# A change to a kernel

A Trainium2 kernel in raw Bass. Each change is traced through the code before it is run; then its result is given, and at the end why.

## The inputs

From the reference program:

~~~python
D_MODEL = 1024
BATCH = 1
SEQ = 1024
DEPTH = 2
CHUNK = 64
EPS = 1e-6
NEG = -1e30
N_EVEN = (DEPTH + 1) // 2
N_ODD = DEPTH // 2
SSD_HEADS = 16
SSD_HEAD_DIM = 64
SSD_INNER = SSD_HEADS * SSD_HEAD_DIM
SSD_GROUPS = 2
SSD_HPG = SSD_HEADS // SSD_GROUPS
SSD_STATE = 128
SSD_GN = SSD_GROUPS * SSD_STATE
SSD_XBC = SSD_INNER + 2 * SSD_GN
SSD_CONV = 4
ML_HEADS = 4
ML_QK_DIM = 128
ML_V_DIM = 256
ML_QK = ML_HEADS * ML_QK_DIM
ML_INNER = ML_HEADS * ML_V_DIM
ML_CONV = 4
DA_HEADS = 8
DA_QK_DIM = 64
DA_V_DIM = 2 * DA_QK_DIM
DA_QK = DA_HEADS * 2 * DA_QK_DIM
DA_INNER = DA_HEADS * DA_V_DIM
Q_BLOCK = 128
ALIBI_SLOPES = tuple(2.0 ** (-8.0 * (h + 1) / DA_HEADS) for h in range(DA_HEADS))
AB_SIZES = (SSD_INNER, SSD_XBC, SSD_HEADS, ML_INNER, ML_QK, ML_QK, ML_INNER, ML_HEADS, ML_HEADS, ML_INNER)
AB_SPLITS = tuple(int(s) for s in np.cumsum(AB_SIZES)[:-1])
AB_COLS = int(sum(AB_SIZES))
AB_OUT = SSD_INNER + ML_INNER
C_COLS = int(sum(C_SIZES))
~~~

The reference program's inputs, by name, type and shape:

~~~text
x: float32 [1, 1024, 1024]
ab_norm_g: float32 [1, 1024]
ab_w_in: float32 [1, 1024, 6680]
ab_ssd_conv_w: float32 [1, 4, 1536]
ab_ssd_conv_b: float32 [1, 1536]
ab_dt_bias: float32 [1, 16]
ab_a_log: float32 [1, 16]
ab_d_skip: float32 [1, 16]
ab_ssd_norm_g: float32 [1, 1024]
ab_ml_conv_w: float32 [1, 4, 1024]
ab_ml_conv_b: float32 [1, 1024]
ab_i_bias: float32 [1, 4]
ab_f_bias: float32 [1, 4]
ab_ml_norm_g: float32 [1, 1024]
ab_w_out: float32 [1, 2048, 1024]
c_norm_g: float32 [1, 1024]
c_w_in: float32 [1, 1024, 4096]
c_lam_q1: float32 [1, 64]
c_lam_k1: float32 [1, 64]
c_lam_q2: float32 [1, 64]
c_lam_k2: float32 [1, 64]
c_subln_g: float32 [1, 128]
c_w_out: float32 [1, 1024, 1024]
final_norm_g: float32 [1024]
~~~

## The kernel

This version passes the check below. Parts that the changes do not touch are left out, as marked.

~~~python
from contextlib import ExitStack
import numpy as np
import concourse.bass as bass
from concourse import mybir
F32 = mybir.dt.float32
F32R = mybir.dt.float32r
BF16 = mybir.dt.bfloat16
ALU = mybir.AluOpType
ACT = mybir.ActivationFunctionType
AX = mybir.AxisListType
P = 128
SEQ = 1024
D = 1024
TILES = SEQ // P
KT = D // P
BLK = 512
EPS = 1e-6
MASKED = -1e30
SSD_HEADS, SSD_DIM, SSD_STATE, SSD_GROUPS = 16, 64, 128, 2
SSD_INNER = SSD_HEADS * SSD_DIM
SSD_XBC = SSD_INNER + 2 * SSD_GROUPS * SSD_STATE
ML_HEADS, ML_QK, ML_V = 4, 128, 256
ML_INNER = ML_HEADS * ML_V
CONV = 4
GATES = SSD_HEADS + 2 * ML_HEADS
DECAYS = SSD_HEADS + ML_HEADS
# ... lines 27 to 55 left out
    def sb(self, name, shape, dt=F32):
        return self.ctx.enter_context(self.nc.sbuf_tensor(f"{self.tag}_{name}", shape, dt))
    def ps(self, name, shape, dt=F32):
# ... lines 59 to 71 left out
                     pattern=[[-1, P]], channel_multiplier=1).then_inc(sem, 1)
PRODUCTS = {"1": ("B11", "11"), "2": ("B21", "12"), "3": ("B22", "s4"), "4": ("T4", "22"), "5": ("T1", "s1"),
            "6": ("T2", "s2"), "7": ("T3", "s3")}
# ... lines 75 to 82 stand in the diff
    nb = nf + nt
    HB, HK = BLK // 2, KT // 2
    kinds = "".join("f" * (n < nf) + "t" * (n < nt) for n in range(max(nf, nt)))
    number = [kinds[:n].count(kinds[n]) for n in range(nb)]
    tokens_upto = [kinds[:n].count("t") for n in range(nb)]
    after = lambda n, kind: n > 0 and kinds[n - 1] == kind
# ... lines 89 to 94 left out
    with ExitStack() as ctx:
# ... lines 96 to 101 left out
        b11, b12, b21, t2 = (m.sb(n, [P, HK, HB]) for n in ("b11", "b12", "b21", "t2"))
        b22 = [m.sb(f"b22{i}", [P, HK, HB]) for i in (0, 1)]
        out_raw = m.sb("out_raw", [P, 4, GAPS + SEQ])
        c_acc = [m.sb(f"c_acc{i}", [P, SEQ]) for i in (0, 1)]
        p1 = m.sb("p1", [P, 2, BLK])
        h_f = [m.sb(f"h_f{i}", [P, KT, P]) for i in (0, 1)]
        s1_f = [m.sb(f"s1_f{i}", [P, HK, P]) for i in (0, 1)]
# ... lines 109 to 115 stand in the diff
        x_in = [p1[:, :, :].rearrange("p a n -> p (a n)"), c_acc[0][:, :], c_acc[1][:, :],
                b22[1][:, :, :].rearrange("p a n -> p (a n)")]
        row_in = s1_f[0][:, 0, :]
# ... lines 119 to 124 stand in the diff
        g_st = [h_f[0][0:GATES, 4 * i:4 * i + 4, :].rearrange("p a b -> p (a b)") for i in (0, 1)]
        flat = lambda t: t[:, :, :].rearrange("p a b -> p (a b)")
        area_a, area_b, area_c, area_d = flat(h_f[1]), flat(s1_f[0]), flat(s1_f[1]), flat(h_f[0])
        per_gate = lambda a, o, w: a[:, o:o + TILES * w].rearrange("p (c g) -> p c g", g=w)
        raw = per_gate(area_a, 0, GATES)
        arg, narg, e, sg, s2 = (per_gate(area_a, 192 + 160 * i, DECAYS) for i in range(5))
        q, sp_, xg = (per_gate(area_b, 160 * i, DECAYS) for i in range(3))
# ... lines 132 to 137 stand in the diff
        table, g_rows = keep["table"], keep["rows"]
        pair = lambda s: [(bank[2 * j], bank[2 * j + 1]) for j in (s // 2 if s < F0 else (s - F0) % 4,)][0]
        t_bank = [[bank[4], bank[5]], [bank[6], bank[7]]]
        g_bank = [bank[6], bank[5]]
# ... lines 142 to 145 left out
        names = """rows_in x_landed0 x_landed1 x_landed2 x_landed3 b11_in b12_in b21_in b22_in0 b22_in1 g_landed ident_ok zeroed
                   rows_T cols_ok squared mean_ok rstd_ok diag_ok x_T d_h d_sum a_hi d_low
                   a_whi l_wlo d_sumw full a_p1 a_first d_out a_out a_tap tapped conv_ok silu_ok c_stored0 c_stored1
                   g_diff g_split g_split_lo g_full g_staged vec_in g_pe g_step g_exp
                   t_stored0 t_stored1 t_stored2 t_stored3 t_stored4 t_stored5 t_stored6 t_stored7""".split()
        S = {n: m.sem(n) for n in names}
        filled = lambda n, p, b: 2 * seq(n, p) + b + 1
        outs = lambda n, e, b: 14 * (n - 1) + 2 * e + b + 1
        C11, U2, U3, C22, U4, C21, C12 = range(7)
        LAST_READ = {"2": C11, "6": U2, "7": U3, "5": U4, "4": C21, "3": C12}
# ... lines 156 to 163 stand in the diff
        def _(sp):
            def load_x(t):
                if t >= XIN:
# ... lines 167 to 253 left out
        def _(gp):
            identity(gp, ident, S["ident_ok"], 2)
            gp.memset(keep["half"][:, :], -0.5).then_inc(S["zeroed"], 1)
            gp.memset(out_raw[:, :, 0:GAPS], 0.0).then_inc(S["zeroed"], 1)
            gp.memset(tri[:, :], 1.0).then_inc(S["zeroed"], 1)
# ... lines 259 to 261 left out
            def scale_of(t):
                r = rstd[:, t:t + 1]
                gp.wait_ge(S["squared"], t + 1)
                gp.tensor_scalar(r, sumsq[:, t:t + 1], 1.0 / D, EPS, ALU.mult, ALU.add).then_inc(S["mean_ok"], 1)
                gp.wait_ge(S["mean_ok"], t + 1)
                gp.tensor_tensor(r, r, half, ALU.pow).then_inc(S["rstd_ok"], 1)
# ... lines 268 to 273 left out
            def low_weights(s):
                n, p = step_at(s)
                gp.wait_ge(S["a_whi"], s + 1)
                gp.tensor_tensor(w_lo[s % SLOTS][:, :, :], operand(n, split_of(n, p))[:, :, :],
                                 w_hi[s % SLOTS][:, :, :].bitcast(F32), ALU.subtract).then_inc(S["l_wlo"], 1)
# ... lines 279 to 299 left out
        def _(act):
# ... lines 301 to 310 left out
            def high_late(t):
# ... lines 312 to 314 left out
                nc.scalar.copy(A["22"][0][:, :, ts], h_f[t % 2][:, HK:KT, :]).then_inc(S["a_hi"], 1)
# ... lines 316 to 347 left out
            def first_tap(n, f):
# ... lines 349 to 358 left out
                nc.scalar.activation(c_acc[f % 2][:, :], out_raw[:, f, 0:SEQ], ACT.Identity, scale=cols[:, i + KT:i + KT + 1],
                                     bias=cols[:, i + KT + CONV * FEAT_T:i + KT + CONV * FEAT_T + 1]).then_inc(S["a_tap"], 1)
# ... lines 361 to 369 left out
            def keep_gates(s):
                act.wait_ge(S["g_full"], s + 1)
                act.wait_ge(S["d_low"], 8 + 5 * 3)
                nc.scalar.copy(g_st[s], g_bank[s][0:GATES, :]).then_inc(S["g_staged"], 1)
# ... lines 374 to 407 left out
            def gate_exps(n):
                if n == 3:
                    act.wait_ge(S["g_step"], 5)
                    nc.scalar.activation(a_neg, vec_bc[:, GATES:], ACT.Exp).then_inc(S["g_exp"], 1)
                    nc.scalar.activation(e, narg, ACT.Exp).then_inc(S["g_exp"], 1)
                if n == 7:
                    act.wait_ge(S["g_step"], 23)
# ... lines 415 to 421 stand in the diff
                gate_exps(n)
                for k, p in enumerate(ORDER):
                    s = seq(n, p)
# ... lines 425 to 442 left out
        def _(dve):
# ... lines 444 to 463 left out
            def sums_of_tile(t):
# ... lines 465 to 470 left out
                dve.tensor_tensor(s1_f[t % 2][:, :, :], h21, h22, ALU.add).then_inc(S["d_sum"], 1)
                dve.wait_ge(S["d_sum"], 4 * u + 1)
                dve.tensor_tensor(h21, raw_11[:, :, ts], h21, ALU.subtract).then_inc(S["d_sum"], 1)
                dve.wait_ge(S["d_sum"], 4 * u + 2)
                dve.tensor_tensor(raw_11[:, :, ts], s1_f[t % 2][:, :, :], raw_11[:, :, ts], ALU.subtract).then_inc(S["d_sum"], 1)
                dve.wait_ge(S["d_sum"], 4 * u + 3)
                dve.tensor_tensor(raw_12[:, :, ts], raw_12[:, :, ts], raw_11[:, :, ts], ALU.subtract).then_inc(S["d_sum"], 1)
# ... lines 478 to 486 left out
            def sum_weights(n, o):
# ... lines 488 to 512 left out
                dve.tensor_tensor(into[:, :, :], x0[:, :, :], x1[:, :, :], ALU.subtract).then_inc(S["d_sumw"], 1)
            def quarters(n, e):
                p = "2675543"[e]
                for b in (0, 1):
# ... lines 517 to 536 left out
                    if e == C21:
                        dve.tensor_tensor(into, src, acc, ALU.subtract).then_inc(S["d_out"], 1)
                    else:
                        dve.tensor_tensor(into, acc, src, ALU.add).then_inc(S["d_out"], 1)
            def conv(n, f):
                i = 4 * number[n] + f
                acc = c_acc[f % 2][:, :]
                raw = lambda j: out_raw[:, f, j:j + SEQ]
# ... lines 545 to 551 left out
            steps = [0]
            def chain(ins):
                steps[0] += 1
                ins.then_inc(S["g_step"], 1)
                dve.wait_ge(S["g_step"], steps[0])
            fg = slice(SSD_HEADS, DECAYS)
            g_ps = {g: pair(st)[0] for st, g in borrowed.items()}
            arrived = lambda g: dve.wait_ge(S["g_pe"], 1 + list(G_FREE).index(g))
            def gate_inputs():
                arrived("raw")
                chain(dve.tensor_copy(vec_bc, g_ps["raw"][:, 256:256 + GATES + SSD_HEADS]))
                chain(dve.tensor_tensor(raw, g_ps["raw"][:, 0:TILES * GATES].rearrange("p (c g) -> p c g", g=GATES),
                                        mid(vec_bc[:, 0:GATES], TILES), ALU.add))
# ... lines 565 to 572 stand in the diff
                chain(dve.reciprocal(sg, q))
                chain(dve.tensor_tensor(sg, sg, e, ALU.mult))
                chain(dve.tensor_tensor(s2, sg, sg, ALU.mult))
                chain(dve.tensor_scalar(q, s2, 1.0 / 15, None, ALU.mult))
                for k in (13, 11, 9, 7, 5, 3):
                    chain(dve.scalar_tensor_tensor(out=q, in0=q, scalar=1.0 / k, in1=s2, op0=ALU.add, op1=ALU.mult))
                chain(dve.scalar_tensor_tensor(out=q, in0=q, scalar=1.0, in1=sg, op0=ALU.add, op1=ALU.mult))
# ... lines 580 to 584 left out
                assert steps[0] == G_NEEDS["sums"]
            def gate_sums():
                arrived("sums")
                chain(dve.tensor_copy(sg, g_ps["sums"][:, 0:TILES * DECAYS].rearrange("p (c h) -> p c h", h=DECAYS)))
                chain(dve.tensor_scalar(table[:, :, T_NACS:T_NACS + SSD_HEADS], sg[:, :, 0:SSD_HEADS], -1.0, None, ALU.mult))
                per_head = lambda t: t.rearrange("p (c h) -> p c h", h=ML_HEADS)
                chain(dve.tensor_tensor(per_head(u_tok), raw[:, :, SSD_HEADS:SSD_HEADS + ML_HEADS], sg[:, :, fg], ALU.subtract))
# ... lines 592 to 602 stand in the diff
                chain(dve.memset(m_prev_row, 0.0))
                chain(dve.tensor_copy(last_row, g_ps["ends"][0:1, 0:2 * CH]))
                assert steps[0] == G_FREE["ends"]
                by_head = lambda t, h: t.rearrange("p (c h) -> p h c", h=ML_HEADS)[:, h, :]
                for h in range(ML_HEADS):
                    chain(dve.tensor_tensor_scan(by_head(m_prev_row[:, ML_HEADS:], h), by_head(last_row[:, 0:CH], h),
# ... lines 609 to 622 left out
            dve.tensor_copy(cols[:, :], bank[3][:, 0:nrows]).then_inc(S["cols_ok"], 1)
            dve.wait_ge(S["cols_ok"], 1)
# ... lines 625 to 637 left out
            dve.tensor_tensor(g_raw[:, KT:, :], g_raw[:, HK:KT, :], g_raw[:, 0:HK, :], ALU.subtract).then_inc(S["g_diff"], 1)
            dve.wait_ge(S["g_diff"], 1)
            dve.tensor_copy(g_hi[:, :, :], g_raw[:, :, :]).then_inc(S["g_split"], 1)
            dve.wait_ge(S["g_split"], 1)
            dve.tensor_tensor(g_lo[:, :, :], g_raw[:, :, :], g_hi[:, :, :].bitcast(F32), ALU.subtract).then_inc(S["g_split_lo"], 1)
# ... lines 643 to 675 left out
        def _(pe):
            def transpose_tile(t):
                pe.wait_ge(S["diag_ok"], t + 1)
                if t == 1:
                    pe.wait_ge(S["cols_ok"], 1)
# ... lines 681 to 688 left out
            def product(n, p):
# ... lines 690 to 702 left out
                for b in (0, 1):
                    if F0 <= s < F0 + 4:
                        pe.wait_ge(S["a_first"], 2 * (s - F0) + b + 1)
                    if s >= F0 + 4:
# ... lines 707 to 711 left out
                        if b == 0 and s in borrowed:
                            pe.wait_ge(S["g_step"], G_FREE[borrowed[s]])
# ... lines 714 to 743 left out
            def gate_products(s, g):
# ... lines 745 to 747 left out
                if G_NEEDS[g]:
                    pe.wait_ge(S["g_step"], G_NEEDS[g])
                if g == "raw":
# ... lines 751 to 753 left out
                    pe.matmul(out[:, 256:256 + GATES + SSD_HEADS], ones_row, vec, start=True, stop=True)
                    for c in range(TILES):
                        mm = pe.transpose(out[:, c * GATES:(c + 1) * GATES], g_st[c // 4][:, (c % 4) * P:(c % 4 + 1) * P],
                                          ident[0:GATES, 0:GATES])
                elif g == "sums":
# ... lines 759 to 765 stand in the diff
                elif g == "starts":
                    mm = pe.transpose(out[0:CH, 0:1], m_prev_row[:, 0:CH], ident[0:1, 0:1])
                else:
                    pe.wait_ge(S["g_exp"], 5)
                    mm = pe.transpose(out[:, 0:CH], e_r, ident[0:CH, 0:CH])
                mm.then_inc(S["g_pe"], 1)
            transpose_tile(0)
            pe.wait_ge(S["rows_in"], 16 * len(rows))
            pe.wait_ge(S["ident_ok"], 2)
            pe.transpose(bank[3][:, 0:nrows], row_in[0:nrows, :], ident[0:nrows, 0:nrows]).then_inc(S["rows_T"], 1)
# ... lines 776 to 787 left out
def load_chunk(sp, chunk, feat, tok, n, par):
    t = bass.ds(n * P, P)
    landed = chunk["landed"][par]
    sp.dma_start(chunk["fe"][par][:, :, :], feat[:, :, t].rearrange("f p t -> p f t")).then_inc(landed, 16)
    sp.dma_start(chunk["gz"][par][:, :, :], tok[t, 0:3 * D].rearrange("p (k n) -> p k n", k=3)).then_inc(landed, 16)
# ... lines 793 to 799 left out
def scan_chunks(nc, keep, yT, feat, tok, chunk, w_out, w_ahead, load_consts):
# ... lines 801 to 803 left out
    with ExitStack() as ctx:
# ... lines 805 to 808 left out
        CH = TILES * ML_HEADS
# ... lines 810 to 814 left out
        b_tok = m.sb("b_tok", [P, SSD_GROUPS, SSD_STATE])
# ... lines 816 to 831 left out
        ssq = m.sb("ssq", [P, 6])
        rms = m.sb("rms", [P, 6])
        d_bc = m.sb("d_bc", [P, SSD_HEADS])
# ... lines 835 to 842 stand in the diff
                   d_meanm d_meany
                   l_xdt l_xe l_xd l_yd l_yz l_sdec l_rstdm l_rstdy""".split()
        S = {n: m.sem(n) for n in names}
# ... lines 846 to 865 left out
        def _(pe):
            pe.wait_ge(S["masks_ok"], 4)
            pe.wait_ge(S["const_in"], 16 * 3)
            pe.transpose(ps[:, 7, 0:AB_OUT_T], row_in[:, :], ident[0:AB_OUT_T, 0:AB_OUT_T]).then_inc(S["cols_T"], 1)
# ... lines 870 to 890 stand in the diff
                for k in range(8):
                    mm = pe.transpose(ps[:, k // 4, (k % 4) * P:(k % 4 + 1) * P], f[:, XS + k, :], ident[:, :])
                mm.then_inc(S["p_xT"], 1)
                pe.wait_ge(S["d_state"], n * 2)
                for k in range(2):
                    pe.transpose(ps[:, 3, k * P:(k + 1) * P], f[:, BT + k, :], ident[:, :])
# ... lines 897 to 903 stand in the diff
                for k in range(4):
                    pe.matmul(ps[:, 6, k * P:(k + 1) * P], g[0:CH, T_SEL + k:T_SEL + k + 1].broadcast_to([CH, P]), g_rows[0:CH, 0, :],
# ... lines 906 to 912 stand in the diff
                pe.wait_ge(S["a_dec"], n * 4 + 3)
                for k in range(4):
                    mm = pe.matmul(ps[:, 4, k * P:(k + 1) * P], f[:, KTL + k, :], f[:, QT + k, :], start=True, stop=True)
# ... lines 916 to 925 left out
            def outputs(n, par, prior):
                f = fe[par]
                pe.wait_ge(S["d_st"], n + 1)
                pe.wait_ge(S["d_qs"], n + 1)
                pe.wait_ge(S["d_cdec"], n + 1)
                pe.wait_ge(S["a_wm"], n + 1)
                pe.wait_ge(S["d_cmem"], n * 4)
                pe.wait_ge(S["a_dec"], n * 4 + 4)
                for h in range(ML_HEADS):
                    pe.matmul(ps[:, 4 + h, 0:VW], st[:, h, :], va[par][:, h, :], start=True, stop=False)
                    mm = pe.matmul(ps[:, 4 + h, 0:VW], qs[:, h, :], cmem[:, h, :], start=False, stop=True)
                    mm.then_inc(S["p_num"], 1)
                if behind_first(n):
                    turn(n - 1, 1)
                pe.wait_ge(S["d_kg"], n + 1)
                pe.wait_ge(S["d_btok"], n + 1)
                pe.wait_ge(S["d_wt"], n * 2 + 2)
                pe.wait_ge(S["d_state"], n * 2)
                for k in range(2):
                    mm = pe.matmul(ps[:, 2 + k, :], f[:, CT + k, :], state[:, k * 512:(k + 1) * 512], start=True, stop=True)
                    mm.then_inc(S["p_yoff"], 1)
                pe.wait_ge(S["l_xdt"], n + 1)
                pe.wait_ge(S["d_xtok"], n * 2 + 2)
                pe.wait_ge(S["d_yT"], n * 4)
                for h in range(SSD_HEADS):
                    mm = pe.matmul(ps[:, h // HG, (h % HG) * SSD_DIM:(h % HG + 1) * SSD_DIM], wt[:, h, :],
                                   xdt[:, h * SSD_DIM:(h + 1) * SSD_DIM], start=True, stop=True)
                    if h % HG == HG - 1:
                        mm.then_inc(S["p_ydiag"], 1)
                for h in range(ML_HEADS):
                    pe.wait_ge(S["d_h"], n * 4 + (h + 1))
                    mm = pe.matmul(ps[:, 4 + h, 0:VW], kg[:, h, :], va[par][:, h, :], start=True, stop=True)
                mm.then_inc(S["p_cmem"], 1)
                pe.wait_ge(S["l_xe"], n + 1)
                pe.wait_ge(S["d_t1"], n * 2 + 2)
                for k in range(2):
                    mm = pe.matmul(ps[:, 2 + k, :], b_tok[:, k, :], xe[:, k * 512:(k + 1) * 512], start=True, stop=True)
                mm.then_inc(S["p_state"], 1)
            weights(0, 0, 0)
            pe.wait_ge(S["zero_ok"], 2)
            pe.wait_ge(S["v_ones"], 2)
# ... lines 967 to 977 left out
        def _(act):
            def decays(n, first):
                if first:
                    act.wait_ge(S["g_ok"], n + 1)
                    act.wait_ge(S["d_wt"], n * 2)
                    act.wait_ge(S["d_eend"], n + 0)
                    act.wait_ge(S["l_xe"], n + 0)
                for q in (0, 1) if first else (2, 3):
                    act.wait_ge(S["p_acs"], n * 4 + (q + 1))
                    for k in range(4):
                        h = 4 * q + k
                        a = nc.scalar.activation(dec[:, h, :], ps[:, 4 + q % 2, k * P:(k + 1) * P], ACT.Exp,
                                                 bias=g[:, T_NACS + h:T_NACS + h + 1])
                    a.then_inc(S["a_dec"], 1)
# ... lines 992 to 1035 left out
        def _(gp):
            gp.memset(ident_bf[:, :], 0.0).then_inc(S["masks_ok"], 1)
            gp.memset(later[:, :], 0.0).then_inc(S["masks_ok"], 1)
            gp.wait_ge(S["masks_ok"], 2)
            gp.affine_select(out=ident_bf[:, :], in_=ident_bf[:, :], compare_op=ALU.not_equal, fill=1.0, base=0,
                             pattern=[[-1, P]], channel_multiplier=1).then_inc(S["masks_ok"], 1)
            gp.affine_select(out=later[:, :], in_=later[:, :], compare_op=ALU.is_ge, fill=MASKED,
                             base=0, pattern=[[1, P]], channel_multiplier=-1).then_inc(S["masks_ok"], 1)
            for v in va:
                gp.memset(v[:, :, ML_V:VW], 1.0).then_inc(S["v_ones"], 1)
            gp.memset(state[:, :], 0.0).then_inc(S["zero_ok"], 1)
            gp.memset(cmem[:, :, :], 0.0).then_inc(S["zero_ok"], 1)
            gp.wait_ge(S["zero_ok"], 2)
            gp.wait_ge(S["drow_ok"], 1)
            def body(n, par, prior):
                gp.wait_ge(S["d_xtok"], n * 2 + 2)
                gp.wait_ge(S["g_ok"], n + 1)
# ... lines 1053 to 1057 left out
                gp.tensor_tensor(hd(xe[:, :]), hd(xdt[:, :]),
                                 dec[:, :, P - 1:P].broadcast_to([P, SSD_HEADS, SSD_DIM]), ALU.mult).then_inc(S["l_xe"], 1)
# ... lines 1060 to 1065 left out
                gp.tensor_tensor(y[:, 0:D], y[:, 0:D], x_tok[:, :], ALU.add).then_inc(S["l_yd"], 1)
                gp.wait_ge(S["d_meanm"], n + 1)
                gp.tensor_tensor(rms[:, 2:6], rms[:, 2:6], half[:, 0:4], ALU.pow).then_inc(S["l_rstdm"], 1)
                gp.wait_ge(S["l_yd"], n + 1)
                gp.wait_ge(in_landed[par], prior * 48 + 48)
                gp.tensor_tensor(y[:, 0:D], y[:, 0:D], gz[par][:, 0, :], ALU.mult).then_inc(S["l_yz"], 1)
                gp.wait_ge(S["d_meany"], n + 1)
                gp.tensor_tensor(rms[:, 0:2], rms[:, 0:2], half[:, 0:2], ALU.pow).then_inc(S["l_rstdy"], 1)
            over(gp, 0, TILES, body)
        @block.vector
        def _(dve):
            dve.wait_ge(S["cols_T"], 1)
# ... lines 1078 to 1090 stand in the diff
                dve.wait_ge(S["l_yd"], n + 0)
                dve.wait_ge(S["l_xdt"], n + 0)
                for k in (0, 1):
                    dve.tensor_copy(x_tok[:, k * 512:(k + 1) * 512], ps[:, k, :]).then_inc(S["d_xtok"], 1)
                dve.wait_ge(S["p_bc"], n + 1)
                dve.tensor_copy(b_tok[:, :, :], ps[:, 3, 0:2 * P].rearrange("p (a t) -> p a t", a=2)).then_inc(S["d_btok"], 1)
# ... lines 1097 to 1103 left out
                dve.wait_ge(in_landed[par], prior * 48 + 48)
                dve.tensor_tensor(qs[:, :, :], fe[par][:, QT:QT + 4, :], b4(7), ALU.mult).then_inc(S["d_qs"], 1)
# ... lines 1106 to 1113 left out
                dve.tensor_tensor(e_end[:, :], dec[:, :, P - 1:P].rearrange("p h a -> p (h a)"),
                                  g[:, T_EACS:T_EACS + SSD_HEADS], ALU.mult).then_inc(S["d_eend"], 1)
# ... lines 1116 to 1127 left out
            def outputs(n, par, prior, next_tables=lambda: None):
# ... lines 1129 to 1134 left out
                dve.tensor_tensor(den2[:, :], den2[:, :], g[:, T_EMT:T_EMT + ML_HEADS], ALU.max).then_inc(S["d_den"], 1)
# ... lines 1136 to 1145 left out
                for k in (0, 1):
                    c = slice(k * 512, (k + 1) * 512)
                    dve.wait_ge(S["p_yoff"], n * 2 + (k + 1))
                    dve.tensor_tensor(hd(t1[:, c]), hd(ps[:, 2 + k, :]),
                                      last(g[:, T_EACS + HG * k:T_EACS + HG * (k + 1)], SSD_DIM), ALU.mult).then_inc(S["d_t1"], 1)
                for k in (0, 1):
# ... lines 1152 to 1154 left out
                    dve.tensor_tensor(y[:, c], ps[:, k, :], t1[:, c], ALU.add).then_inc(S["d_y"], 1)
                dve.wait_ge(S["a_sqm"], n * 4 + 4)
                dve.tensor_scalar(rms[:, 2:6], ssq[:, 2:6], 1.0 / ML_V, EPS, ALU.mult, ALU.add).then_inc(S["d_meanm"], 1)
                dve.wait_ge(S["p_cmem"], n + 1)
                for h in range(ML_HEADS):
                    dve.scalar_tensor_tensor(out=cmem[:, h, :], in0=cmem[:, h, :], scalar=c_dec[:, h:h + 1],
                                             in1=ps[:, 4 + h, 0:VW], op0=ALU.mult, op1=ALU.add).then_inc(S["d_cmem"], 1)
# ... lines 1162 to 1164 left out
                for k in (0, 1):
                    c = slice(k * 512, (k + 1) * 512)
                    dve.tensor_tensor(state[:, c], state[:, c], ps[:, 2 + k, :], ALU.add).then_inc(S["d_state"], 1)
                dve.wait_ge(S["l_rstdm"], n + 1)
                for h in range(ML_HEADS):
                    v = slice(h * ML_V, (h + 1) * ML_V)
                    yb = y[:, D + h * ML_V:D + (h + 1) * ML_V]
                    a = dve.scalar_tensor_tensor(out=yb, in0=yb, scalar=rms[:, 2 + h:3 + h], in1=gz[par][:, 1, v],
                                                 op0=ALU.mult, op1=ALU.mult)
                a.then_inc(S["d_yb"], 1)
# ... lines 1175 to 1185 stand in the diff
            ssd_means(TILES - 1)
            turn(TILES - 1, 0)
            turn(TILES - 1, 1)
def out_projection(nc, tag, yT, x, w_out, w_ahead, x1):
# ... lines 1190 to 1192 left out
    with ExitStack() as ctx:
# ... lines 1194 to 1201 left out
        ps = m.ps("ps", [P, 8, 512])
        S = {n: m.sem(n) for n in "a_yhi a_whi d_ylo d_wlo p_part d_x1 x_landed x1_stored".split()}
# ... lines 1204 to 1226 left out
        half = lambda t, c: t[:, 4 * (c % 2):4 * (c % 2) + 4, :, :]
        whole = lambda c: yT[:, 4 * (c % 2):4 * (c % 2) + 4, QT * (c // 2 % Q):QT * (c // 2 % Q) + QT, :]
        @block.scalar
        def _(act):
            for i in range(PIECES):
                if i >= 2:
                    act.wait_ge(S["p_part"], TILES * (i - 1))
                for c in (2 * i, 2 * i + 1):
                    nc.scalar.copy(half(y_hi[i % 2], c), whole(c)).then_inc(S["a_yhi"], 1)
# ... lines 1236 to 1239 left out
        def _(dve):
            def residual(j):
                dve.wait_ge(S["x_landed"], 16 * (j + 1))
                for t in range(TILES):
                    dve.wait_ge(S["p_part"], TILES * (Q * (j + 1) - 1) + t + 1)
                    dve.tensor_tensor(xr[:, t, :], ps[:, t, :], xr[:, t, :], ALU.add).then_inc(S["d_x1"], 1)
            for i in range(PIECES):
                if i == Q + 1:
                    residual(0)
                for c in (2 * i, 2 * i + 1):
                    dve.wait_ge(S["a_yhi"], c + 1)
                    dve.tensor_tensor(half(y_lo[i % 2], c), whole(c), half(y_hi[i % 2], c).bitcast(F32),
                                      ALU.subtract).then_inc(S["d_ylo"], 1)
                    if c % 2 == 0:
                        dve.wait_ge(S["a_whi"], i + 1)
                        dve.tensor_tensor(w_lo[i % 2][:, :, :], w_raw[i % 2][:, :, :], w_hi[i % 2][:, :, :].bitcast(F32),
                                          ALU.subtract).then_inc(S["d_wlo"], 1)
# ... lines 1257 to 1276 left out
def layer2(nc, x1, norm_g, w_in, lams, subln_g, w_out, final_g, yt_dram, z_dram, out):
# ... lines 1278 to 1329 left out
    BATCH = 4
    OUT_ORDER = (0, 1, 2, 3, 6, 7, 5, 4)
    at_upto = [sum(n % TILES // 4 + 1 for n in range(m)) for m in range(N + 1)]
    with ExitStack() as ctx:
# ... lines 1334 to 1352 left out
        ident = m.sb("ident", [P, P])
# ... lines 1354 to 1357 left out
        half = m.sb("half", [P, BATCH])
# ... lines 1359 to 1368 left out
        ps = m.ps("ps", [P, 8, 512])
# ... lines 1370 to 1391 left out
        S = {n: m.sem(n) for n in names}
# ... lines 1393 to 1399 left out
        def _(sp):
# ... lines 1401 to 1429 left out
            with nc.allow_non_contiguous_dma(reason="a column of 128 gains"):
                sp.dma_start(row_in[0:KT, :], norm_g).then_inc(S["rows_in"], 16)
# ... lines 1432 to 1437 left out
            for i, r in enumerate(lams):
                sp.dma_start(lam_in[:, i, :], r.broadcast_to([P, F])).then_inc(S["const_in"], 16)
# ... lines 1440 to 1476 left out
            sp.dma_start(fin[:, :], final_g.broadcast_to([P, D])).then_inc(S["fin_in"], 16)
# ... lines 1478 to 1490 left out
        def _(gp):
            def low_unit(u):
                w = u % UNITS_RING
                gp.wait_ge(S["w_high"], u + 1)
                gp.tensor_tensor(w_lo[:, w, :], w_raw[u % W_RAW][:, :], w_hi[:, w, :].bitcast(F32),
                                 ALU.subtract).then_inc(S["l_wlo"], 1)
            gp.memset(ident[:, :], 0.0).then_inc(S["pool_ok"], 1)
            gp.memset(half[:, :], -0.5).then_inc(S["pool_ok"], 1)
# ... lines 1499 to 1502 left out
            for t in range(TILES):
# ... lines 1504 to 1507 left out
                gp.tensor_scalar(r, sumsq[t % 2][:, :], 1.0 / D, EPS, ALU.mult, ALU.add).then_inc(S["mean_ok"], 1)
                gp.wait_ge(S["mean_ok"], t + 1)
                gp.tensor_tensor(r, r, half[:, 0:1], ALU.pow).then_inc(S["rstd_ok"], 1)
                if t < EARLY:
# ... lines 1512 to 1514 left out
                    gp.tensor_tensor(diag[t % 2], ident[:, :], r.broadcast_to([P, P]), ALU.mult).then_inc(S["diag_ok"], 1)
# ... lines 1516 to 1530 left out
            def norm(b):
                gp.wait_ge(S["d_mean"], b + 1)
                gp.tensor_tensor(rs[b % 2][:, :], rs[b % 2][:, :], half[:, :], ALU.pow).then_inc(S["l_rstd"], 1)
# ... lines 1534 to 1544 left out
            for i in range(TILES):
                gp.wait_ge(S["d_fmean"], i + 1)
                gp.tensor_tensor(fs[:, i:i + 1], fs[:, i:i + 1], half[:, 0:1], ALU.pow).then_inc(S["l_frstd"], 1)
        @block.scalar
        def _(act):
# ... lines 1550 to 1572 left out
            def keep(g):
# ... lines 1574 to 1665 left out
        def _(dve):
# ... lines 1667 to 1673 left out
            def low(t):
                ts = slice(t * P, (t + 1) * P)
                for s in (0, 1):
                    dve.wait_ge(S["hhi_ok"], t * 2 + (s + 1))
                    dve.tensor_tensor(h_lo[:, 4 * s:4 * s + 4, ts], h_f[t % 2][s],
                                      h_hi[:, 4 * s:4 * s + 4, ts].bitcast(F32), ALU.subtract).then_inc(S["h_ok"], 1)
# ... lines 1680 to 1697 left out
            def maxima(n):
# ... lines 1699 to 1704 left out
                for j, s in ((0, s0[n % 2]), (1, s1[n % 2])):
                    dve.tensor_tensor_reduce(s[:, 0:W], score[j][:, 0:W], neg_dist[:, SEQ - W:SEQ], -SLOPES[h], 3e38,
                                             ALU.add, ALU.min, nm[n % 2][:, j:j + 1]).then_inc(S["d_t"], 1)
            def combine(n):
# ... lines 1709 to 1718 left out
                dve.scalar_tensor_tensor(out=s0[b][:, 0:W], in0=s1[b][:, 0:W], scalar=coef[b][:, 0:1],
                                         in1=s0[b][:, 0:W], op0=ALU.mult, op1=ALU.add).then_inc(S["d_a"], 1)
# ... lines 1721 to 1726 left out
            def head_means(b):
                dve.wait_ge(S["a_ss"], BATCH * (b + 1))
                dve.tensor_scalar(rs[b % 2][:, :], rs[b % 2][:, :], 1.0 / DA_V, EPS, ALU.mult, ALU.add).then_inc(S["d_mean"], 1)
# ... lines 1730 to 1739 left out
            def gate_low(h):
                dve.wait_ge(S["a_yghi"], h + 1)
                dve.tensor_tensor(h_lo[:, h, :], yg[h % 2], h_hi[:, h, :].bitcast(F32), ALU.subtract).then_inc(S["d_yglo"], 1)
            dve.wait_ge(S["rows_T"], 1)
            dve.tensor_copy(cols[:, :], ps[:, 5, 0:KT]).then_inc(S["cols_ok"], 1)
            dve.wait_ge(S["cols_ok"], 1)
# ... lines 1746 to 1757 left out
            for i in (0, 1):
                dve.tensor_tensor_reduce(lam_w[:, i, :], lam_in[:, 2 * i, :], lam_in[:, 2 * i + 1, :], 1.0, 0.0,
                                         ALU.mult, ALU.add, lam2[:, i:i + 1]).then_inc(S["lam_sum"], 1)
# ... lines 1761 to 1764 left out
            dve.tensor_tensor(neg_lam[:, :], lam2[:, 1:2], lam2[:, 0:1], ALU.subtract).then_inc(S["lam_ok"], 1)
            dve.wait_ge(S["lam_ok"], 1)
            dve.tensor_scalar(neg_lam[:, :], neg_lam[:, :], -LAMBDA_INIT, None, ALU.add).then_inc(S["lam_ok"], 1)
# ... lines 1768 to 1803 left out
            def out_half(j, i):
                t, c = OUT_ORDER[i], slice(j * BLK, (j + 1) * BLK)
                dve.wait_ge(S["p_c"], TILES * j + i + 1)
                dve.tensor_tensor(x2[t][:, c], ps[:, t, :], x2[t][:, c], ALU.add).then_inc(S["d_x2"], 1)
# ... lines 1808 to 1825 left out
        def _(pe):
# ... lines 1827 to 1839 left out
            def step(i):
                g, k = divmod(i, KT)
                kind, a, b = groups[g]
                bank = bank_of(g)
# ... lines 1844 to 1917 left out
            pe.transpose(ps[:, 5, 0:KT], row_in[0:KT, :], ident[0:KT, 0:KT]).then_inc(S["rows_T"], 1)
# ... lines 1919 to 1966 left out
            for t in OUT_ORDER:
                out_step(0, t, KT - 1).then_inc(S["p_c"], 1)
# ... lines 1969 to 1974 left out
def hybrid(nc, x, ab_norm_g, ab_w_in, ab_ssd_conv_w, ab_ssd_conv_b, ab_dt_bias, ab_a_log, ab_d_skip, ab_ssd_norm_g,
# ... lines 1976 to 1979 left out
    def rows(v):
# ... lines 1981 to 1985 left out
    taps = [r for j in range(CONV) for r in (rows(ab_ssd_conv_w[0, j:j + 1, :]), rows(ab_ml_conv_w[0, j:j + 1, :]))]
    with ExitStack() as outer:
        outer.enter_context(nc.cleanup_on_exit())
# ... lines 1989 to 1995 stand in the diff
                       (C_OG, ACT.Sigmoid), (C_OG + BLK, ACT.Sigmoid), (C_V, ACT.Copy), (C_V + BLK, ACT.Copy)],
                      tok0, (ab_dt_bias, ab_i_bias, ab_f_bias, ab_a_log))
        y = Part(nc, outer, "y")
        yT = y.sb("yT", [P, TILES, AB_OUT_T, P])
        w_ahead = dict(raw=[y.sb(f"w_raw{i}", [P, OUT_QT, D // 2]) for i in (0, 1)],
# ... lines 2001 to 2037 left out
~~~

## The check

Each version is built for the chip and then run in the instruction-level simulator with its race detector on. The run must end, and the outputs must be finite and agree with the reference within bounds. A version can fail by a data race, a semaphore race, a deadlock, NaN or inf, wrong values, a read of memory that it has not written, or a refusal by the build. The simulator fills memory that was never written with NaN and refuses most reads of bytes that still belong to an earlier tile.

## Change 1, to the kernel above

~~~diff
--- before.py
+++ after.py
@@ -75,8 +75,8 @@
 ORDER = "1267543"
 FIRST = (("B11", "11"), ("B21", "12"), ("B12", "11"), ("B22", "12"), ("B11", "s1"), ("D21", "22"), ("B12", "s1"), ("T3", "22"))
 SLOTS = 3
-T_DT, T_DA, T_EACS, T_NACS, T_U, T_EMT = 0, 16, 32, 48, 64, 68
-T_SEL, T_ALL = 72, 76
+T_DT, T_EACS, T_NACS, T_U, T_EMT = 0, 16, 32, 48, 52
+T_SEL, T_ALL = 56, 64
 def projection_ab(nc, keep, x, w_in, rows, feat_cols, feat_out, tok_blocks, tok_out, vectors):
     nrows = sum(r.shape[0] for r in rows)
     nf, nt = len(feat_cols), len(tok_blocks)
@@ -109,7 +109,6 @@
         cols = m.sb("cols", [P, nrows])
         sumsq = m.sb("sumsq", [P, TILES])
         rstd = m.sb("rstd", [P, TILES])
-        g_hi = m.sb("g_hi", [P, KT + HK, GATES], F32R)
         g_lo = m.sb("g_lo", [P, KT + HK, GATES], F32R)
         bank = [m.ps(f"bank{i}", [P, 512]) for i in range(8)]
         XIN = 4
@@ -119,6 +118,7 @@
         ident, tri, half = keep["ident"], keep["tri"], keep["half"][:, 0:1]
         junk = keep["table"][:, :, :].rearrange("p c k -> p (c k)").bitcast(BF16)[:, 0:D]
         diag = [keep["rows"][:, i, :] for i in (0, 1)]
+        g_hi = keep["dec_rows"][:, :].rearrange("p (k g) -> p k g", g=GATES)
         g_raw = p1[:, :, :].rearrange("p a n -> p (a n)")[:, 0:(KT + HK) * GATES].rearrange("p (k g) -> p k g", g=GATES)
         raw_11 = out_raw[:, :, GAPS + BLK:GAPS + SEQ]
         raw_12 = out_raw[:, :, GAPS:GAPS + BLK]
@@ -132,6 +132,9 @@
         vec_bc, a_neg = area_c[:, 0:GATES + SSD_HEADS], area_c[:, 40:40 + SSD_HEADS]
         vec, ones_row = area_c[0:1, 64:64 + GATES + SSD_HEADS], area_c[0:1, 128:128 + P]
         u_tok, b_tok = area_c[:, 256:288], area_c[:, 288:320]
+        acs = area_a[:, 192:192 + 2 * P]
+        acs_part = lambda i: acs.rearrange("p (j r s h) -> p s j r h", j=2, s=2, h=SSD_HEADS)[:, i, :, :, :]
+        dec_rows = keep["dec_rows"][:, 0:2 * P].rearrange("p (j t) -> p j t", j=2)
         CH = TILES * ML_HEADS
         u_r, b_r, l_r, m_r, e_r = (area_d[0:CH, P * i:P * (i + 1)] for i in range(5))
         last_row, m_prev_row, m_prev = area_d[0:1, 640:640 + 2 * CH], area_d[0:1, 704:704 + CH + ML_HEADS], area_d[0:CH, 768:769]
@@ -156,8 +159,8 @@
         sum_at = lambda n, o: ("D21", "T3").index(o) + 1 if n == 0 else 2 + 4 * (n - 1) + ("T1", "T2", "T3", "T4").index(o) + 1
         area_id = lambda i, k, b: 4 * i + 2 * k + b
         G_AT = {(2, 1): "raw", (6, 1): "sums", (8, 1): "rows", (10, 1): "ends", (11, 1): "starts", (12, 4): "floors"}
-        G_FREE = {"raw": 2, "sums": 23, "rows": 31, "ends": 34, "starts": 39, "floors": 44}
-        G_NEEDS = {"raw": 0, "sums": 22, "rows": 27, "ends": 38 - 6, "starts": 38, "floors": 43}
+        G_FREE = {"raw": 2, "sums": 23, "rows": 35, "ends": 38, "starts": 43, "floors": 48}
+        G_NEEDS = {"raw": 0, "sums": 22, "rows": 32, "ends": 36, "starts": 42, "floors": 47}
         borrowed = {seq(n, ORDER[k]) + 1: g for (n, k), g in G_AT.items()}
         block = ctx.enter_context(nc.Block())
         @block.sync
@@ -415,7 +418,7 @@
                     nc.scalar.activation(table[:, :, T_EACS:T_EACS + SSD_HEADS], sg[:, :, 0:SSD_HEADS], ACT.Exp
                                          ).then_inc(S["g_exp"], 1)
                 if n == 12:
-                    act.wait_ge(S["g_step"], 43)
+                    act.wait_ge(S["g_step"], 47)
                     nc.scalar.activation(g_rows[0:CH, 1, :], g_rows[0:CH, 1, :], ACT.Exp).then_inc(S["g_exp"], 1)
                     nc.scalar.activation(e_r, e_r, ACT.Exp, scale=-1.0).then_inc(S["g_exp"], 1)
             for n in range(1, nb):
@@ -565,8 +568,9 @@
                 chain(dve.tensor_copy(arg[:, :, 0:SSD_HEADS], raw[:, :, 0:SSD_HEADS]))
                 chain(dve.tensor_scalar(arg[:, :, fg], raw[:, :, SSD_HEADS + ML_HEADS:GATES], -1.0, None, ALU.mult))
                 chain(dve.scalar_tensor_tensor(out=narg, in0=arg, scalar=-1.0, in1=arg, op0=ALU.mult, op1=ALU.min))
-                chain(dve.tensor_copy(table[:, :, T_SEL:T_SEL + ML_HEADS],
-                                      ident[:, 0:CH].rearrange("p (c h) -> p c h", h=ML_HEADS)))
+                chain(dve.tensor_copy(table[:, :, T_SEL:T_ALL].rearrange("p c (b h) -> p c b h", b=2),
+                                      ident[:, 0:CH].rearrange("p (c h) -> p c h", h=ML_HEADS).unsqueeze(2).broadcast_to(
+                                          [P, TILES, 2, ML_HEADS])))
             def softplus():
                 dve.wait_ge(S["g_exp"], 2)
                 chain(dve.tensor_scalar(q, e, 2.0, None, ALU.add))
@@ -592,11 +596,17 @@
                 chain(dve.tensor_copy(table[:, :, T_U:T_U + ML_HEADS], per_head(u_tok)))
                 chain(dve.tensor_copy(per_head(b_tok), sg[:, :, fg]))
                 chain(dve.tensor_copy(table[:, :, T_DT:T_DT + SSD_HEADS], sp_[:, :, 0:SSD_HEADS]))
-                chain(dve.tensor_copy(table[:, :, T_DA:T_DA + SSD_HEADS], xg[:, :, 0:SSD_HEADS]))
+                by_parity = sg[:, :, 0:SSD_HEADS].rearrange("p (r j) h -> p j r h", j=2)
+                for j in (0, 1):
+                    chain(dve.tensor_copy(acs_part(0)[:, j, :, :].bitcast(F32R), by_parity[:, j, :, :]))
+                    chain(dve.tensor_tensor(acs_part(1)[:, j, :, :].bitcast(F32R), by_parity[:, j, :, :], acs_part(0)[:, j, :, :],
+                                            ALU.subtract))
+                assert steps[0] == 32
             def row_maxima():
                 arrived("rows")
                 chain(dve.tensor_copy(u_r, g_ps["rows"][0:CH, 0:P]))
                 chain(dve.tensor_copy(b_r, g_ps["rows"][0:CH, P:2 * P]))
+                chain(dve.tensor_copy(dec_rows, g_ps["rows"][:, 2 * P:4 * P].rearrange("p (j t) -> p j t", j=2)))
                 chain(dve.tensor_tensor_scan(l_r, u_r, u_r, u_r[:, 0:1], ALU.max, ALU.max))
             def chunk_starts():
                 arrived("ends")
@@ -759,7 +769,9 @@
                     mm = pe.matmul(out[:, 0:TILES * DECAYS], tri[:, :], xg.rearrange("p c h -> p (c h)"), start=True, stop=True)
                 elif g == "rows":
                     pe.transpose(out[0:CH, 0:P], u_tok, ident[:, :])
-                    mm = pe.transpose(out[0:CH, P:2 * P], b_tok, ident[:, :])
+                    pe.transpose(out[0:CH, P:2 * P], b_tok, ident[:, :])
+                    for j in (0, 1):
+                        mm = pe.transpose(out[:, (2 + j) * P:(3 + j) * P], acs[:, j * P:(j + 1) * P], ident[:, :])
                 elif g == "ends":
                     pe.transpose(out[0:1, 0:CH], l_r[:, P - 1:P], ident[0:CH, 0:CH])
                     mm = pe.transpose(out[0:1, CH:2 * CH], b_r[:, P - 1:P], ident[0:CH, 0:CH])
@@ -835,8 +847,11 @@
         gcols = m.sb("gcols", [P, AB_OUT_T])
         ident, tri, half, table = keep["ident"], keep["tri"], keep["half"], keep["table"]
         g_rows = keep["rows"]
+        dec_rows = keep["dec_rows"][:, 0:2 * P].rearrange("p (j t) -> p j t", j=2)
+        heads_of = m.sb("heads_of", [P, TILES // 2, SSD_HEADS], F32R)
+        head_sel = m.sb("head_sel", [P, SSD_HEADS], F32R)
         ps = m.ps("ps", [P, 8, 512])
-        names = """drow_T cols_T cols_ok drow_ok v_ones zero_ok masks_ok g_ok
+        names = """drow_T cols_T cols_ok drow_ok v_ones zero_ok masks_ok heads_ok g_ok sel_ok
                    p_xT p_bc p_kT p_acs p_negm p_wint p_qk p_num p_yoff p_ydiag p_state p_cmem p_yT
                    d_xtok d_btok a_dec a_wm a_sqm a_sqy a_ynorm
                    d_wt d_eend d_st d_qs d_cdec d_gk d_kg d_den d_h d_cmem d_t1 d_y d_state d_yb d_yT
@@ -870,21 +885,21 @@
             pe.matmul(ps[:, 6, 0:SSD_HEADS], tri[0:1, :], drow[:, :], start=True, stop=True).then_inc(S["drow_T"], 1)
             pe.wait_ge(S["cols_ok"], 1)
             pe.wait_ge(S["drow_ok"], 1)
-            def decays(n, q):
+            def decays(n, par, q):
                 bank = 4 + q % 2
                 if q >= 2:
                     pe.wait_ge(S["a_dec"], n * 4 + (q - 1))
                 for k in range(4):
-                    h = T_DA + 4 * q + k
-                    pe.matmul(ps[:, bank, k * P:(k + 1) * P], g[:, h:h + 1].broadcast_to([P, P]), tri[:, :],
+                    h = 4 * q + k
+                    pe.matmul(ps[:, bank, k * P:(k + 1) * P], head_sel[:, h:h + 1].broadcast_to([P, P]), dec_rows[:, par, :],
                               start=(k == 0), stop=False, skip_group_check=True)
                 pe.matmul(ps[:, bank, :], ident_bf[:, :], mid(later[:, :], 4), start=False, stop=True,
                           skip_group_check=True).then_inc(S["p_acs"], 1)
             def weights(n, par, prior):
-                pe.wait_ge(S["g_ok"], n + 1)
+                pe.wait_ge(S["sel_ok"], n + 1)
                 pe.wait_ge(S["d_cmem"], n * 4)
-                decays(n, 0)
-                decays(n, 1)
+                decays(n, par, 0)
+                decays(n, par, 1)
                 pe.wait_ge(in_landed[par], prior * 48 + 48)
                 f = fe[par]
                 pe.wait_ge(S["d_y"], n * 2)
@@ -897,7 +912,7 @@
                 for k in range(2):
                     mm = pe.matmul(ps[:, 3, (2 + k) * P:(3 + k) * P], f[:, BT + k, :], f[:, CT + k, :], start=True, stop=True)
                 mm.then_inc(S["p_bc"], 1)
-                decays(n, 2)
+                decays(n, par, 2)
                 for k in range(4):
                     mm = pe.matmul(ps[:, 7, k * P:(k + 1) * P], g[0:CH, T_SEL + k:T_SEL + k + 1].broadcast_to([CH, P]), g_rows[0:CH, 1, :], start=True, stop=True)
                 mm.then_inc(S["p_wint"], 1)
@@ -906,7 +921,7 @@
                               start=(k == 0), stop=False, skip_group_check=True)
                 pe.matmul(ps[:, 6, :], ident_bf[:, :], mid(later[:, :], 4), start=False, stop=True,
                           skip_group_check=True).then_inc(S["p_negm"], 1)
-                decays(n, 3)
+                decays(n, par, 3)
                 for k in range(4):
                     mm = pe.transpose(ps[:, 2, k * P:(k + 1) * P], f[:, KTL + k, :], ident[:, :])
                 mm.then_inc(S["p_kT"], 1)
@@ -1078,13 +1093,18 @@
             dve.tensor_copy(gcols[:, :], ps[:, 7, 0:AB_OUT_T]).then_inc(S["cols_ok"], 1)
             dve.wait_ge(S["drow_T"], 1)
             dve.tensor_copy(d_bc[:, :], ps[:, 6, 0:SSD_HEADS]).then_inc(S["drow_ok"], 1)
-            def tables(n):
+            by_part = ident[:, :].rearrange("p (r s h) -> p s r h", s=2, h=SSD_HEADS)
+            dve.tensor_tensor(heads_of[:, :, :], by_part[:, 0, :, :], by_part[:, 1, :, :], ALU.add).then_inc(S["heads_ok"], 1)
+            dve.wait_ge(S["heads_ok"], 1)
+            def tables(n, prior):
                 dve.wait_ge(S["a_dec"], n * 4)
                 dve.wait_ge(S["a_wm"], n + 0)
                 dve.wait_ge(S["p_wint"], n + 0)
                 dve.wait_ge(S["l_xdt"], n + 0)
                 dve.tensor_scalar(g[:, :], table[:, bass.ds(n, 1), :].rearrange("p a k -> p (a k)"), 1.0, None,
                                   ALU.mult).then_inc(S["g_ok"], 1)
+                dve.tensor_scalar(head_sel[:, :], heads_of[:, bass.ds(prior, 1), :].rearrange("p a h -> p (a h)"), 1.0, None,
+                                  ALU.mult).then_inc(S["sel_ok"], 1)
                 dve.wait_ge(S["g_ok"], n + 1)
             def weights(n, par, prior, means=lambda: None, turned=lambda: None):
                 dve.wait_ge(S["p_xT"], n + 1)
@@ -1175,11 +1195,11 @@
             def ssd_means(n):
                 dve.wait_ge(S["a_sqy"], n * 2 + 2)
                 dve.tensor_scalar(rms[:, 0:2], ssq[:, 0:2], 1.0 / 512, EPS, ALU.mult, ALU.add).then_inc(S["d_meany"], 1)
-            tables(0)
+            tables(0, 0)
             weights(0, 0, 0)
             dve.wait_ge(S["zero_ok"], 2)
             def body(n, par, prior):
-                outputs(n, par, prior, lambda: tables(n + 1))
+                outputs(n, par, prior, lambda: tables(n + 1, prior + par))
                 weights(n + 1, 1 - par, prior + par, lambda: ssd_means(n), lambda: turn(n, 0))
             over(dve, 0, TILES - 1, body)
             outputs(TILES - 1, 1, (TILES - 1) // 2)
@@ -1989,7 +2009,7 @@
         o = Part(nc, outer, "k")
         keep = dict(table=o.sb("table", [P, TILES, T_ALL]), rows=o.sb("rows", [P, 2, P]), ident=o.sb("ident", [P, P]),
                     tri=o.sb("tri", [P, P]),
-                    half=o.sb("half", [P, ML_HEADS]))
+                    half=o.sb("half", [P, ML_HEADS]), dec_rows=o.sb("dec_rows", [P, (KT + KT // 2) * GATES], F32R))
         projection_ab(nc, keep, x_in, ab_w_in[0], [rows(ab_norm_g)] + taps + [rows(ab_ssd_conv_b), rows(ab_ml_conv_b)],
                       [C_XBC, C_XBC + BLK, C_XBC + 2 * BLK, C_Q, C_K], feat0,
                       [(C_ZA, ACT.Silu), (C_ZA + BLK, ACT.Silu), (C_ZB, ACT.Silu), (C_ZB + BLK, ACT.Silu),
~~~

### Trace

1. The diff in order.
- Constants: `T_DA` goes. EACS, NACS, U, EMT, SEL sit at 16, 32, 48, 52, 56, and `T_ALL` is 64 (was 76).
- Projection: `g_hi` leaves its own tensor for `keep["dec_rows"]`. `acs` is named over `area_a[:, 192:448]`, and `dec_rows` over the first 256 columns of the kept tensor.
- `G_FREE`, `G_NEEDS` and the ACT literal 43 (now 47) are renumbered.
- DVE gate chain: the SEL copy fills 8 columns. Four split steps replace the DA copy. One copy to `dec_rows` is added.
- PE "rows": two more transposes into columns 256:512 of the borrowed bank.
- Scan: new `heads_of`, `head_sel`, `heads_ok`, `sel_ok`. The decay matmuls use `head_sel` and `dec_rows[:, par, :]`. PE waits on `sel_ok` instead of `g_ok`. `tables` takes `prior`.
- `keep` gains `dec_rows`, [P, 12*24 = 288] F32R.

2. Table layout. DT 0:16, EACS 16:32, NACS 32:48, U 48:52, EMT 52:56, SEL 56:64. Does `g` copy an unwritten column? The SEL copy writes `T_SEL:T_ALL`, columns 56 to 63, for every chunk. Its source is `ident[:, 0:CH]`, viewed [P,8,4], unsqueezed to [P,8,1,4] and broadcast to [P,8,2,4], which matches the output shape. Columns 60:64 hold a harmless duplicate. `junk` needs 1024 bf16 columns, and 8*64 fp32 is exactly 1024 bf16, so `[:, 0:D]` still fits.

3. Step numbers. `gate_inputs` makes 6 steps. The printed softplus lines give 7 to 11, six in the loop to 17, then 18. The left-out part reaches 22 by its assert. `gate_sums`: `sg` copy 23, NACS 24, u_tok 25, table U 26, b_tok 27, DT 28. The `j` loop gives 29, 30 for j=0 and 31, 32 for j=1. `assert steps[0] == 32` holds and `G_NEEDS["rows"]` = 32.
`row_maxima`: u_r 33, b_r 34, dec_rows 35, l_r 36. `G_FREE["rows"]` = 35 covers the last PSUM read, and "ends" needs 36, the scan. `chunk_starts`: memset 37, last_row 38 = `G_FREE["ends"]`, and four scans reach 42 = `G_NEEDS["starts"]`. The old 38, 39, 43, 44 become 42, 43, 47, 48, each shifted by 4, as is the ACT wait. The unchanged waits 5 and 23 lie before the insertion. No cycle arises: PE waits for 32, and DVE reaches 32 needing only "sums", issued earlier.

4. Does `acs` overwrite something live? In `area_a`, raw is 0:192, arg 192:352, narg 352:512, e 512:672, sg 672:832. `acs` covers arg and part of narg. ACT reads narg for `e`, and DVE waits `g_exp` 2 at the head of softplus, before step 29. The printed reads of arg are chained at step 5. Lines 580 to 584 are left out, but they sit in the chain at or before step 22, so any DVE read there is finished. ACT's EACS read is of `sg`, which is only read by the new steps. Closed.

5. Split arithmetic. `acs` columns decode as j*128 + r*32 + s*16 + h with r of 4. `acs_part(i)[:, j]` is [P,4,16]. `by_parity` maps chunk 2r+j to [j][r], the same [P,4,16]. Part 0 is the rounded value and part 1 the residual, and the residual waits for part 0 through `chain`. The outputs are bitcast F32R and the inputs are F32. All SBUF operands start at partition 0.

6. "rows" products. `out[0:32, 0:128]`, `out[0:32, 128:256]`, `out[:, 256:384]`, `out[:, 384:512]` end at 512 fp32, one bank. Does a later transpose's clear damage earlier ones? The Trainium skill's PSUM page says only bits are cleared, not data, and nothing accumulates here. `mm` is now the last transpose, so `g_pe` comes after all four, matmuls completing in program order by the TensorE page. DVE copies [P,2,128] from PSUM into F32R `dec_rows`, a VectorE read of PSUM and write of SBUF, both legal.

7. `g_hi` sharing bytes with `dec_rows`. The view [P,12,24] fills all 288 columns. Its writer is the `g_hi` copy with `g_split`. Could PE still read it when step 35 writes? The gates reach `g_bank` under `g_full`, ACT copies them to `g_st`, and PE transposes `g_st` for "raw". DVE's step 35 follows `arrived("rows")`, a later PE increment. Every gate matmul is therefore earlier in PE's ordered stream and finished. Closed.

8. Selector. `by_part` views ident as s, r, h. `heads_of[p, r, h]` is 1 at p = r*32+h and at p = r*32+16+h. DVE waits `heads_ok` before reading it. With `prior` = r and `par` = j, the product over p is hi + lo of acs for chunk 2r+j at column t, on every output row. That is the cumulative sum that da times `tri` gave before, and the NACS bias subtracts the same `sg`.
Is `prior` right? n=0: `tables(0, 0)`. Body n=0, par 0 gives chunk 1 with prior 0. n=1, par 1 gives chunk 2 with prior 1. n=6, par 0, prior 3 gives chunk 7 with prior 3. `heads_of` has 4 entries, so there is no overrun. On PE, `weights(n, par, prior)` uses the parity that also picks `fe[par]`.

9. Does the `sel_ok` wait cover `g`? PE reads `g[0:CH, T_SEL + k ...]` and no longer waits `g_ok` there. `g` is written by the DVE instruction just before `head_sel`. The Trainium skill calls the VectorE queue strict FIFO, yet warns that DRAIN alone does not make a same-engine read-after-write safe. Here the reader is another engine, waiting on the completion of the later instruction, and instruction-attached increments fire on completion. Both instructions are `tensor_scalar`, and the one over 64 columns starts first. The skill does not state outright that an earlier DVE write has landed when a later one completes, though a FIFO pipe supports it. The code leans on this elsewhere: `a.then_inc(S["d_yb"], 1)` marks four writes with one increment. This is a small residual risk.

10. Overwriting `head_sel`. `tables(n+1)` waits `a_dec` >= 4(n+1). ACT's fourth decay of chunk n waited `p_acs` 4n+4, which the `ident_bf` matmul raises after the last `head_sel` matmul. So all PE reads are done. n=0: values 4 and 4. n=6: 28 and 28. The PE reads of `g` for T_SEL lie ahead of `decays(n, par, 3)`, hence covered too. `dec_rows` is never written in the scan.

11. Operand legality. Stationary `head_sel[:, h:h+1].broadcast_to([P, P])` and moving `dec_rows[:, par, :]` are both F32R, each written into an F32R tensor. The bf16 mask matmul accumulates after them in the same fp32 bank, with start only at k==0, as in the previous scheme. One oddity: `dve.tensor_scalar(head_sel, heads_of...)` reads F32R without the bitcast used elsewhere. Input and output share a dtype, and the values 0 and 1 survive any rounding. The Trainium skill does not say that such a read is barred.

12. Precision: hi plus lo keeps roughly twice the rounded mantissa, so the exponent differences stay near fp32 quality.

13. Space. In the projection, 1152 bytes move and the table shrinks by 8*12*4 = 384. In the scan the growth is 1152 + 256 + 64 - 384, about 1 KiB, less whatever `g` loses. The total cannot be formed from the printed lines and the growth is small. The two added semaphores are few.

14. Weighing. Counts, layout, lifetimes and the selector all close. The riskiest new access is PE's read of `head_sel` and `g` behind `sel_ok`, closed by `pe.wait_ge(S["sel_ok"], n + 1)` and, for the overwrite, `dve.wait_ge(S["a_dec"], n * 4)`. Remaining doubts are a build objection to the F32R input and the unseen space total. The forecast is a pass.

Verdict before the run: it passes the check (chance of passing: 84 in 100).

### Result

The version passed the check.

## Why change 1 passed

A near version read memory that it had not written, or went out of bounds:

~~~text
RuntimeError: Attempt to read data for sbuf tensor k_table (id: 6) accessed memory that's partially uninitialized
~~~

From that version to this one:

~~~diff
--- before.py
+++ after.py
@@ -76,6 +76,6 @@
 FIRST = (("B11", "11"), ("B21", "12"), ("B12", "11"), ("B22", "12"), ("B11", "s1"), ("D21", "22"), ("B12", "s1"), ("T3", "22"))
 SLOTS = 3
-T_DT, T_DA, T_EACS, T_NACS, T_U, T_EMT = 0, 16, 32, 48, 64, 68
-T_SEL, T_ALL = 72, 76
+T_DT, T_EACS, T_NACS, T_U, T_EMT = 0, 16, 32, 48, 52
+T_SEL, T_ALL = 56, 64
 def projection_ab(nc, keep, x, w_in, rows, feat_cols, feat_out, tok_blocks, tok_out, vectors):
     nrows = sum(r.shape[0] for r in rows)
@@ -569,6 +569,7 @@
                 chain(dve.tensor_scalar(arg[:, :, fg], raw[:, :, SSD_HEADS + ML_HEADS:GATES], -1.0, None, ALU.mult))
                 chain(dve.scalar_tensor_tensor(out=narg, in0=arg, scalar=-1.0, in1=arg, op0=ALU.mult, op1=ALU.min))
-                chain(dve.tensor_copy(table[:, :, T_SEL:T_SEL + ML_HEADS],
-                                      ident[:, 0:CH].rearrange("p (c h) -> p c h", h=ML_HEADS)))
+                chain(dve.tensor_copy(table[:, :, T_SEL:T_ALL].rearrange("p c (b h) -> p c b h", b=2),
+                                      ident[:, 0:CH].rearrange("p (c h) -> p c h", h=ML_HEADS).unsqueeze(2).broadcast_to(
+                                          [P, TILES, 2, ML_HEADS])))
             def softplus():
                 dve.wait_ge(S["g_exp"], 2)
~~~

The change deletes the only copy into the old `T_DA` columns, 16 to 31 of each chunk's row. `tables` still copies the whole row: `dve.tensor_scalar(g[:, :], table[:, bass.ds(n, 1), :]...`. Every column below `T_ALL` therefore needs a writer.

The near version keeps `T_DA` and `T_ALL` = 76 but no longer writes those 16 columns. The message names `k_table` as "partially uninitialized"; the reader is likely this full-row copy, since the message names no instruction. `junk` views the first 1024 bf16 columns, 512 fp32 words. If it is written in the left-out lines, it reaches only column 55 of chunk 6, so chunk 7's hole at words 548 to 563 stays unwritten.

Here `T_DT, T_EACS, T_NACS, T_U, T_EMT = 0, 16, 32, 48, 52` closes the hole, and the copy into `table[:, :, T_SEL:T_ALL]` gives columns 56 to 63 a named writer, the duplicate 60 to 63 included. Widths 16+16+16+4+4+8 make 64. The deciding rule, no read of unwritten bytes, comes from the check and the message. A build with the new constants but the narrow SEL copy was not run; `junk` spans all 512 words at this width.

The trace in hindsight. The forecast was right. Step 2 decided it: it asked whether `g` copies an unwritten column and closed that with the SEL copy over 56 to 63. The recounts hold: 32 at the assert, 35 and 36 around `dec_rows`, 42 before "starts", 28 and 28 at n=6, and 1088 bytes of growth in the scan before the 48 that `g`, which takes a whole table row, loses. The pass settles two doubts of steps 11 and 13 for the build: the F32R input of the `head_sel` copy and the space. Step 9's residual doubt about `sel_ok` covering `g` is settled in the simulator only; on a chip it was not run. Steps 3 and 4 lean partly on left-out lines, bounded by the assert at the "sums" count. Step 14 ranked `sel_ok` as riskiest, while the near run broke at the table.

To carry over. When a change removes the writer of one field in a packed table that is later copied a whole row at a time, add up the remaining fields' widths against the row width and name a writer for every column, padding included.
